# A change to a kernel

A Trainium2 kernel in raw Bass. Each change is traced through the code before it is run; then its result is given, and at the end why.

## The inputs

From the reference program:

~~~python
D_MODEL = 1024
BATCH = 1
SEQ = 512
DEPTH = 2
DEC_BATCH = 8
DEC_SEQ = 8
PAST_LEN = 2048
PAGE_SIZE = 128
N_A = DEPTH // 2
N_B = DEPTH - N_A
MEM_W = D_MODEL // 4
H_MEM = 4
MEM_HD = MEM_W // H_MEM
N_MEM = 256
RET_HD = 128
H_RET = (D_MODEL - MEM_W) // RET_HD
RET_W = H_RET * RET_HD
RET_CHUNK = 128
V_HD = 128
H_MLA = (D_MODEL - MEM_W) // V_HD
MLA_W = H_MLA * V_HD
Q_LORA = 384
KV_LORA = 256
NOPE = 128
ROPE = 64
Q_BLOCK = 128
D_FF = 4 * D_MODEL
ROPE_BASE = 10000.0
EPS = 1e-6
kernel_name = 'yoco_retention_mla_memory_decoder_step'
F32 = jnp.float32
~~~

The reference program's inputs, by name, type and shape:

~~~text
x_prompt: float32 [1, 512, 1024]
x_sample: float32 [8, 8, 1024]
mem_prompt: float32 [1, 256, 1024]
state_ret: float32 [1, 8, 6, 128, 128]
cache_mla: float32 [160, 128, 320]
cache_mem_k: float32 [2, 8, 256, 4, 64]
cache_mem_v: float32 [2, 8, 256, 4, 64]
page_table: int32 [8, 16]
a_norm1: float32 [1, 1024]
a_w_in: float32 [1, 1024, 3328]
a_w_out: float32 [1, 1024, 1024]
b_norm1: float32 [1, 1024]
b_w_in: float32 [1, 1024, 640]
b_q_norm: float32 [1, 384]
b_w_qb: float32 [1, 384, 1152]
b_w_out: float32 [1, 1024, 1024]
kv_norm: float32 [1024]
w_dkv: float32 [1024, 320]
kv_a_norm: float32 [256]
w_uk: float32 [6, 256, 128]
w_uv: float32 [6, 256, 128]
mem_norm: float32 [2, 1024]
w_mem_k: float32 [2, 1024, 256]
w_mem_v: float32 [2, 1024, 256]
mlp_norm: float32 [2, 1024]
w_up: float32 [2, 1024, 4096]
w_down: float32 [2, 4096, 1024]
final_norm: float32 [1024]
~~~

## The kernel

This version passes the check below. Parts that the changes do not touch are left out, as marked.

~~~python
from contextlib import ExitStack
import numpy as np
import concourse.bass as bass
from concourse import mybir
F32 = mybir.dt.float32
F32R = mybir.dt.float32r
I32 = mybir.dt.int32
ALU = mybir.AluOpType
ACT = mybir.ActivationFunctionType
AX = mybir.AxisListType.X
P = 128
D = 1024
KD = D // P
SEQ, NB, TS = 512, 8, 8
NS = NB * TS
ROWS = SEQ + NS
HALF = ROWS // 2
RT = SEQ // P
DEPTH = 2
H_MEM, MEM_HD, NMEM, MEM_W = 4, 64, 256, 256
H_RET, RET_W = 6, 768
H_MLA, Q_LORA, KV, NOPE, ROPE = 6, 384, 256, 128, 64
# ... lines 23 to 25 left out
NPAGES = PAST // PAGE
EPS = 1e-6
MLA_SCALE = float(NOPE + ROPE) ** -0.5
MEM_SCALE = float(MEM_HD) ** -0.5
# ... lines 30 to 38 left out
M_MEM = 0
M_Z = M_MEM + 4 * DEPTH
M_OUT = [0, 0]
M_MLP = [0, 0]
M_OUT[0] = M_Z + 2 + 4 * H_RET
# ... lines 44 to 47 left out
M_OUT[1] = M_QB + H_MLA + H_MLA // 2
# ... lines 49 to 52 left out
LAP = 2 * GROUP
G_A1, G_MEM, G_MLP, G_KVN, G_B1, G_FIN, G_BQ, G_KVA = 0, 8, 24, 40, 48, 56, 64, 67
N_GAIN = 69
BASE = 16512
TILE = ROWS * 4
ACTS = KD * TILE
A_RES = BASE
A_XH = A_RES + ACTS
A_XL = A_XH + ACTS
A_MH = A_XL + ACTS
A_ML = A_MH + ACTS
# ... lines 64 to 66 left out
A_KT = A_WL + NSPLIT * KD * P * 4
A_MROW = A_KT + DEPTH * 2 * NMEM * 4
A_IDENT = A_MROW + DEPTH * 2 * 512 * 4
A_ONES = A_IDENT + 512
A_GAIN = A_ONES + 512
A_VEC = A_GAIN + 288
A_RSTD = A_VEC + 256
A_SS = A_RSTD + TILE
# ... lines 75 to 80 left out
class Count:
    def __init__(self, sem):
        self.sem, self.n, self.lap, self.i, self.at = sem, 0, 0, None, 0
    def enter(self, i, lap):
        self.i, self.lap, self.at = i, lap, self.n
    def leave(self, laps):
        assert self.n - self.at == self.lap, (self.n - self.at, self.lap)
        self.n, self.i = self.at + laps * self.lap, None
    def value(self):
        return self.n if self.i is None else self.i * self.lap + self.n
def at(pos, i, lap=LAP):
    return pos if i is None else i * lap + pos
def halves(ap):
    return ap.rearrange("p (a b) -> p a b", a=2)
def build(nc, t, o):
    with ExitStack() as ctx:
        def sb(name, shape, dtype, where):
            size = int(np.prod(shape[1:])) * 4
            assert where >= BASE and where % 32 == 0 and where + size <= SB_END, (name, where, size)
            return nc.alloc_sbuf_tensor_at(name, shape, dtype, offset=where)
        def sem(name):
            return ctx.enter_context(nc.semaphore(name))
        res = sb("res", [P, KD, ROWS], F32, A_RES)
        xh = sb("xh", [P, KD, ROWS], F32R, A_XH)
        xl = sb("xl", [P, KD, ROWS], F32R, A_XL)
        mh = sb("mh", [P, KD, ROWS], F32R, A_MH)
        ml = sb("ml", [P, KD, ROWS], F32R, A_ML)
# ... lines 108 to 111 left out
        mrow = sb("mrow", [P, DEPTH, 2, 2 * MEM_W], F32, A_MROW)
        ident = sb("ident", [P, P], F32, A_IDENT)
        ones = sb("ones", [P, P], F32, A_ONES)
        gain = sb("gain", [P, N_GAIN], F32, A_GAIN)
        rstd = sb("rstd", [P, ROWS], F32, A_RSTD)
        ss = sb("ss", [P, ROWS], F32, A_SS)
        sq = sb("sq", [P, ROWS], F32, A_SQ)
        t1 = sb("t1", [P, ROWS], F32, A_T1)
        t2 = sb("t2", [P, ROWS], F32, A_T2)
        qm = sb("qm", [P, 2, ROWS], F32, A_QM)
        def area(start):
            where = [start]
            def take(name, shape, dtype=F32):
                w = where[0]
                where[0] += (int(np.prod(shape[1:])) * 4 + 31) // 32 * 32
# ... lines 127 to 133 stand in the diff
        takeA = area(A_FREE)
        ropeC = takeA("ropeC", [P, ROWS])
        ropeS = takeA("ropeS", [P, ROWS])
        maskA = takeA("maskA", [P, H_RET, P])
# ... lines 138 to 158 left out
        memT = sb("memT", [P, KD, NMEM], F32, z0)
# ... lines 160 to 172 left out
        for layer in range(DEPTH):
# ... lines 174 to 199 left out
        uv = sb("uv", [P, 2, H_MLA, P], F32, A_KT)
        CH = 8 * CKR * 4
        pages = [sb(f"pages{n}", [P, 2, 4, CKR], F32, (A_RAW + n * CH) if n < 2 else (A_XH + (n - 2) * CH)) for n in range(6)]
        cTs = [sb(f"cTs{n}", [P, 2, 3, CHUNK], F32, (A_ML, A_RAW + 2 * CH)[n]) for n in range(2)]
        S = sb("S", [P, PAST + NEW], F32, A_XH + 4 * CH)
        sPT = sb("sPT", [P, NPAGES, P], F32, A_RSTD)
# ... lines 206 to 219 stand in the diff
        dve_own, act_own, pool_own = sem("dve_own"), sem("act_own"), sem("pool_own")
        xT_ready = sem("xT_ready")
        xT_taken = sem("xT_taken")
        x_hi, x_lo = sem("x_hi"), sem("x_lo")
        sq_ready, sq_used = sem("sq_ready"), sem("sq_used")
# ... lines 225 to 231 stand in the diff
        me_sc, me_max, me_exp, me_norm = sem("me_sc"), sem("me_max"), sem("me_exp"), sem("me_norm")
        me_tr, me_pt, me_pv, me_hi, me_lo = sem("me_tr"), sem("me_pt"), sem("me_pv"), sem("me_hi"), sem("me_lo")
        ms_kc = [sem(f"ms_kc{n}") for n in range(4)]
        ms_vc = [sem(f"ms_vc{n}") for n in range(4)]
        ms_q, ms_tr, ms_kT = sem("ms_q"), sem("ms_tr"), sem("ms_kT")
        ms_sc, ms_max, ms_exp, ms_ptr, ms_pt, ms_pv, ms_o, ms_otr, ms_hi, ms_lo = (
            sem(f"ms_{n}") for n in ("sc", "max", "exp", "ptr", "pt", "pv", "o", "otr", "hi", "lo"))
        s0_in = sem("s0_in")
        s_out = sem("s_out")
        r_rows, r_act, r_dve, r_kv, r_os, r_state, r_o, r_osb = (
            sem(f"r_{n}") for n in ("rows", "act", "dve", "kv", "os", "state", "o", "osb"))
        r_cent, r_sq, r_var, r_std, r_mix, r_hi, r_lo = (
            sem(f"r_{n}") for n in ("cent", "sq", "var", "std", "mix", "hi", "lo"))
        b_in, uk_in, uk_tr, uk_T = sem("b_in"), sem("uk_in"), sem("uk_tr"), sem("uk_T")
        c_done = sem("c_done")
        c_tr, c_row = sem("c_tr"), sem("c_row")
        qa_hi, qa_lo, qr_ready = sem("qa_hi"), sem("qa_lo"), sem("qr_ready")
        ab_ps, ab_taken = sem("ab_ps"), sem("ab_taken")
# ... lines 250 to 260 stand in the diff
            return w[0:k * P, col:col + P].rearrange("(k p) n -> p k n", p=P)
        @block.sync
        def _(sp):
            def load(m, src, i=None, k=KD):
# ... lines 265 to 270 stand in the diff
                        load(M_MEM + 4 * layer + 2 * which + j, wcols(w[layer], P * j))
            wa = t["a_w_in"][0]
            for j in range(2):
                load(M_Z + j, wcols(wa, 4 * RET_W + P * j))
# ... lines 275 to 277 left out
            def out_and_mlp(layer, w_out):
                for j in range(KD):
                    load(M_OUT[layer] + j, wcols(w_out, P * j))
                m0 = M_MLP[layer]
                up, down = t["w_up"][layer], t["w_down"][layer]
                with sp.Fori(0, NGROUP) as i:
                    for j in range(GROUP):
                        load(m0 + j, up[:, bass.ds(i * (GROUP * P) + j * P, P)].rearrange("(k p) n -> p k n", p=P), i)
                    for j in range(KD):
                        load(m0 + GROUP + j, down[bass.ds(i * (GROUP * P), GROUP * P), P * j:P * j + P].rearrange("(k p) n -> p k n", p=P), i)
# ... lines 288 to 291 left out
            sp.wait_ge(wlo_ready, m - NRAW + 1)
            kr_w = t["w_dkv"][:, KV:CKR].rearrange("(k p) n -> p k n", p=P)
            for n in range(2):
                sp.dma_start(raw[:, m % NRAW, :, 64 * n:64 * n + 64], kr_w).then_inc(w_loaded[m % NRAW], 16)
# ... lines 296 to 300 left out
            for j in range(H_MLA // 2):
                m = M_QB + H_MLA + j
                sp.wait_ge(wlo_ready, m - NRAW + 1)
                for n in range(2):
                    c = (NOPE + ROPE) * (2 * j + n) + NOPE
                    sp.dma_start(raw[:, m % NRAW, 0:3, 64 * n:64 * n + 64],
# ... lines 307 to 312 stand in the diff
        for m in range(M_END):
            total[m % NRAW] += 32 if m in double else 16
            loaded_value[m] = total[m % NRAW]
        def k_tiles(m):
            return 3 if M_QB <= m < M_OUT[1] else KD
        @block.gpsimd
        def _(pool):
# ... lines 320 to 331 stand in the diff
                d = dst[:, :] if len(dst.shape) == 2 else dst[:, :, :]
                pool.dma_start(d, src).then_inc(consts_in, 16)
# ... lines 334 to 353 left out
            pool.wait_ge(kv_rows, 8)
# ... lines 355 to 368 left out
            pool.wait_ge(s_out, 32 * H_RET)
            pool.wait_ge(r_lo, H_RET)
# ... lines 371 to 373 left out
            pool.wait_ge(acc_ready, M_QB)
# ... lines 375 to 383 left out
            for c in range(2):
                pool.dma_start(uv[:, c, :, :], t["w_uv"][:, P * c:P * c + P, :].rearrange("h p n -> p h n")).then_inc(uv_in, 16)
            pool.wait_ge(table_in, 16)
            pool.wait_ge(acc_ready, M_OUT[1])
            for n in range(16):
# ... lines 389 to 427 stand in the diff
                pe.wait_ge(sq_used, squares)
# ... lines 429 to 438 stand in the diff
                    for kk in range(2):
                        for r in range(2):
                            last = pe.transpose(ps[:, b, 256 * kk + P * r:256 * kk + P * r + P],
                                                memrow[:, r, P * (2 * n + kk):P * (2 * n + kk) + P], ident[:, :])
                elif n < 4 + KD:
                    for r in range(RT):
                        last = pe.transpose(ps[:, b, P * r:P * r + P], xrow[:, r, P * (n - 4):P * (n - 4) + P], ident[:, :])
                else:
                    for kk in range(KD):
# ... lines 448 to 453 stand in the diff
                for j in range(4):
# ... lines 455 to 462 stand in the diff
                for r in range(2):
# ... lines 464 to 472 stand in the diff
                if k == 0:
                    pe.wait_ge(acc_free, M_OUT[layer])
# ... lines 475 to 506 left out
            def mem_samples(layer, side):
                mb, bank = mem[layer], 4
                kc, vc, kcT, qb = mb["kc"], mb["vc"], mb["kcT"], mb["qblk"]
                def keys(b):
# ... lines 511 to 513 left out
                    elif layer == 0:
                        pe.wait_ge(std_ready, 2)
                        pe.wait_ge(kv_rows, 8)
# ... lines 517 to 555 left out
                G = 2 * layer
# ... lines 557 to 579 left out
            def ret_rows(h):
                zq, zk, zv = (z[:, h % 2, x, :] for x in range(3))
                pe.wait_ge(acc_free, M_Z + 2 + 4 * h + 3)
# ... lines 583 to 625 left out
            for h in range(1, H_RET):
                for part in range(4):
                    z_tile(h, part)
                    (ret_rows, ret_kv, ret_out, ret_var)[part](h - 1)
            last_head = (ret_rows, ret_kv, ret_out, ret_var)
            for k in range(12):
# ... lines 632 to 642 stand in the diff
                m0, h0 = M_MLP[layer], GROUP * NGROUP * layer
                def group(i, base):
                    for j in range(GROUP):
                        dense(m0 + base + j, tiles(xh), tiles(xl), i=i, k=KD,
                              ready=(x_lo, lambda kk: x0 + kk + 1) if j == 0 else None)
                    for j in range(KD):
                        dense(m0 + base + GROUP + j, tiles(mh), tiles(ml), i=i, k=KD,
# ... lines 650 to 656 stand in the diff
            stats(34)
            for j in range(5):
                dense(M_BIN + j, tiles(mh), tiles(ml), ready=(mem_lo, lambda kk: 16 + kk + 1) if j == 0 else None)
# ... lines 660 to 665 left out
            def turn(n):
# ... lines 667 to 672 left out
                if n <= RT:
                    rows = P if n < RT else NS
                    for c in range(2):
                        pe.transpose(ps[0:rows, bank, P * c:P * c + P], cT[:, c, P * n:P * n + rows], ident[:, :])
                    pe.transpose(ps[0:rows, bank, 2 * P:2 * P + 64], krT[0:64, P * n:P * n + rows], ident[0:64, 0:64]).then_inc(c_tr, 1)
# ... lines 678 to 701 left out
            def p_scores(n):
# ... lines 703 to 705 left out
                if n >= 3:
                    pe.wait_ge(p_exp, n - 2)
# ... lines 708 to 713 left out
            def p_values(i):
                pe.wait_ge(p_pt, H_MLA * (i + 1))
# ... lines 716 to 724 left out
            for n in range(UNITS_P):
# ... lines 726 to 728 left out
                if n >= 2:
                    pe.wait_ge(p_pt, n - 1)
# ... lines 731 to 737 left out
            pe.wait_ge(l_q, 1)
            def l_transposes(n, bb):
# ... lines 740 to 742 left out
                if x >= 2:
                    pe.wait_ge(l_evA, x - 1)
                    pe.wait_ge(l_evB, x - 1)
                s = 3 * (x % 2)
                pg = pages[n % 6]
# ... lines 748 to 752 left out
            def l_scores(n):
                pair = n // 4
                pe.wait_ge(l_evA, 2 * n + 2)
                pe.wait_ge(l_evB, 2 * n + 2)
                if n >= 2:
                    pe.wait_ge(l_S, n - 1)
                if pair and n % 4 == 0:
                    pe.wait_ge(l_newS, pair)
                if pair and n % 4 == 1:
                    pe.wait_ge(l_ol, pair)
# ... lines 763 to 769 left out
            def l_back(pair):
                pe.wait_ge(l_o, pair + 1)
# ... lines 772 to 777 left out
            for pair in range(4):
# ... lines 779 to 788 left out
                pe.wait_ge(l_S, 4 * pair + 3)
# ... lines 790 to 802 left out
                pe.wait_ge(l_evA, sets)
                pe.wait_ge(l_evB, sets)
                pe.wait_ge(l_exp, pair + 1)
# ... lines 806 to 809 left out
                pe.transpose(ps[0:NEW, 5, 0:P], S[:, PAST:PAST + NEW], ident[:, :]).then_inc(l_ptr, 1)
                pe.wait_ge(l_S, 4 * pair + 4)
                for kt in range(NPAGES):
                    if kt % 4 == 0:
# ... lines 814 to 821 stand in the diff
                              start=False, stop=True)
                last.then_inc(l_pv, 1)
            l_back(3)
            pe.wait_ge(l_ol, 4)
            pe.wait_ge(uv_in, 32)
            for h in range(H_MLA):
                if h >= 2:
                    pe.wait_ge(uv_lo, h - 1)
                for half in range(2):
                    for c in range(2):
# ... lines 832 to 848 stand in the diff
            own = Count(act_own)
            def do(ins, count=own):
                ins.then_inc(count.sem, 1)
                count.n += 1
# ... lines 853 to 859 stand in the diff
                if m >= 2 or i is not None:
                    act.wait_ge(acc_ready, at(m - 1, i))
                k = k_tiles(m)
                do(f(wh[:, m % 2, 0:k, :], raw[:, m % NRAW, 0:k, :], ACT.Copy), C[whi_ready])
            def squares(src, n=ROWS):
                if C[sq_ready].n:
                    act.wait_ge(sq_used, C[sq_ready].n)
                do(f(sq[:, 0:n], src, ACT.Square), C[sq_ready])
            def root(nth, width, out, n=HALF):
                act.wait_ge(ss_ps, nth)
                if n == HALF:
                    do(f(halves(out), ps[:, 4:6, 0:HALF], ACT.Sqrt, bias=EPS, scale=1.0 / width), C[std_ready])
                else:
# ... lines 873 to 899 stand in the diff
                    act.wait_ge(me_max, u0 + k + 1)
                    v = 16 * (k % 2)
                    if k >= 2:
                        act.wait_ge(me_tr, u0 + k - 1)
                    for b in range(2):
                        do(f(mb["E"][:, k % 2, b, :], ps[:, k % 2, 256 * b:256 * b + 256], ACT.Exp,
                             bias=vec[:, v + 4 + b:v + 5 + b], scale=MEM_SCALE, accum_out=vec[:, v + 8 + b:v + 9 + b]),
# ... lines 907 to 917 left out
            def mem_samples(layer, side):
# ... lines 919 to 926 left out
                def heads(G):
                    g = G % 2
                    act.wait_ge(ms_otr, G + 1)
                    for a in range(2):
                        for j in range(2):
                            src = ps[64 * a:64 * a + 64, 7, P * j:P * j + P].rearrange("p (b h t) -> p b h t", b=4, h=H_MEM)[:, :, 2 * j + a, :]
                            dst = mh[64 * a:64 * a + 64, 6 + j, SEQ + 32 * g:SEQ + 32 * g + 32].rearrange("p (b t) -> p b t", b=4)
                            do(f(dst, src, ACT.Copy), C[ms_hi])
                G = 2 * layer
# ... lines 936 to 966 left out
            def z_tile(h, part):
                m = M_Z + 2 + 4 * h + part
                w_head(m + 1)
                if part == 3:
                    act.wait_ge(acc_free, m + 1)
# ... lines 972 to 982 left out
            def out_and_mlp(layer, g_next):
                for j in range(KD):
                    w_head(M_OUT[layer] + j + 1)
                    act.wait_ge(acc_free, M_OUT[layer] + j + 1)
                    squares(res[:, j, :])
                    head(xh[:, j, :], res[:, j, :], G_MLP + 8 * layer + j, C[x_hi])
                root((3, 7)[layer], D, rstd[:, :])
                m0 = M_MLP[layer]
                def group(base, i=None):
                    last = i is None
                    for j in range(GROUP):
                        w_head(m0 + base + j + 1, i)
                        act.wait_ge(acc_free, at(m0 + base + j + 1, i))
                        do(f(t2[:, :], t1[:, :], ACT.Square))
                        do(f(mh[:, j, :], t2[:, :], ACT.Copy), C[h_hi])
                    for j in range(KD):
                        m = m0 + base + GROUP + j
                        if m + 1 < M_END:
                            w_head(m + 1, i)
                        if last:
                            act.wait_ge(acc_free, m + 1)
# ... lines 1004 to 1009 stand in the diff
                    group(0, i)
                for c in (own, C[whi_ready], C[h_hi]):
                    c.leave(NGROUP - 1)
                group(LAP * (NGROUP - 1))
# ... lines 1014 to 1018 left out
            for m in range(M_KV, M_QB):
                w_head(m + 1)
                act.wait_ge(acc_free, m + 1)
# ... lines 1022 to 1033 left out
            def p_exponentials(n):
                if n >= RT * H_MLA:
                    return
                keys, v = P * (n // H_MLA + 1), 16 * (n % 3)
                act.wait_ge(p_max, n + 1)
                if n >= 3:
                    act.wait_ge(p_tr, n - 2)
                do(f(mE[:, n % 3, 0:keys], ps[:, n % 3, 0:keys], ACT.Exp, bias=vec[:, v + 1:v + 2], scale=MLA_SCALE,
                     accum_out=vec[:, v + 2:v + 3]), C[p_exp])
            p_exponentials(0)
# ... lines 1044 to 1054 stand in the diff
                if n >= 2:
                    act.wait_ge(l_sc, n - 1)
                s = 3 * (x % 2)
                do(f(cTs[n % 2][:, bb, 0, :], ps[:, s, :], ACT.Copy))
# ... lines 1059 to 1061 left out
            for pair in range(4):
# ... lines 1063 to 1074 left out
                    l_ev(4 * pair + 4, 1)
                act.wait_ge(l_max, pair + 1)
                do(f(S[:, :], S[:, :], ACT.Exp, bias=vec[:, 33:34], scale=MLA_SCALE, accum_out=vec[:, 34:35]), C[l_exp])
            w_head(M_OUT[1])
            for h in range(H_MLA):
# ... lines 1080 to 1090 stand in the diff
            def do(ins, count=own):
# ... lines 1092 to 1101 stand in the diff
                k = k_tiles(m)
                do(tt(wl[:, m % 2, 0:k, :], raw[:, m % NRAW, 0:k, :], wh[:, m % 2, 0:k, :].bitcast(F32), ALU.subtract), C[wlo_ready])
            def tail(dst, src, g, hi, count):
                do(stt(dst, src, gain[:, g:g + 1], hi.bitcast(F32), ALU.mult, ALU.subtract), count)
            def add_squares(first, n=ROWS):
                dve.wait_ge(sq_ready, C[sq_used].n + 1)
                if first is None:
                    do(tt(ss[:, 0:n], ss[:, 0:n], sq[:, 0:n], ALU.add), C[sq_used])
                else:
                    if first:
                        dve.wait_ge(ss_ps, first)
                    do(copy(ss[:, 0:n], sq[:, 0:n]), C[sq_used])
            def invert(nth, out):
                dve.wait_ge(std_ready, nth)
                do(dve.reciprocal(out, out))
# ... lines 1117 to 1151 stand in the diff
                w_tail(M_Z + j + 1)
                scaled(M_Z + j, qm[:, j, :], rstd[:, :])
            def mem_queries(layer):
# ... lines 1155 to 1181 left out
            def mem_samples(layer, side):
# ... lines 1183 to 1206 left out
                G = 2 * layer
# ... lines 1208 to 1244 left out
            def ret_kv(h):
# ... lines 1246 to 1251 left out
                for half in range(2):
                    part = s0[:, 4 * half:4 * half + 4, :]
# ... lines 1254 to 1264 left out
            def z_tile(h, part):
                m = M_Z + 2 + 4 * h + part
                w_tail(m + 1)
                dst = z[:, h % 2, part, :]
                if part < 2:
                    dve.wait_ge(acc_ready, m + 1)
# ... lines 1271 to 1291 left out
            def add_residual(m, j, i=None):
                dve.wait_ge(acc_ready, at(m + 1, i))
                do(tt(halves(res[:, j, :]), halves(res[:, j, :]), acc(m), ALU.add), C[acc_free])
            def out_and_mlp(layer, g_next):
                for j in range(KD):
# ... lines 1297 to 1299 left out
                    dve.wait_ge(x_hi, C[x_lo].n + 1)
# ... lines 1301 to 1303 left out
                def group(base, i=None):
                    last = i is None
                    for j in range(GROUP):
                        m = m0 + base + j
                        w_tail(m + 1, i)
                        dve.wait_ge(acc_ready, at(m + 1, i))
                        do(stt(halves(t1[:, :]), acc(m), 0.0, halves(rstd[:, :]), ALU.max, ALU.mult), C[acc_free])
                        dve.wait_ge(h_hi, at(h0 + base // 2 + j + 1, i, GROUP))
                        do(tt(ml[:, j, :], t2[:, :], mh[:, j, :].bitcast(F32), ALU.subtract), C[h_lo])
                    for j in range(KD):
# ... lines 1314 to 1317 left out
                        if last:
                            add_squares((3, 7)[layer] if j == 0 else None)
                            if g_next is not None:
                                dve.wait_ge(x_hi, C[x_lo].n + 1)
# ... lines 1322 to 1330 left out
            for kk in range(KD):
                if kk == 1:
                    invert(4, rstd[:, :])
                dve.wait_ge(mem_hi, 16 + kk + 1)
                tail(ml[:, kk, :], res[:, kk, :], G_B1 + kk, mh[:, kk, :], C[mem_lo])
            def rotary(m, out, r, signal):
                dve.wait_ge(acc_ready, m + 1)
# ... lines 1338 to 1375 left out
            for k in range(12):
                mem_step(1, k)
                if k <= RT:
                    rows = P if k < RT else NS
# ... lines 1380 to 1397 left out
            def p_maxima(n):
                if n >= RT * H_MLA:
                    return
                i, v = n // H_MLA, 16 * (n % 3)
                dve.wait_ge(p_sc, n + 1)
                last = ps[:, n % 3, P * i:P * i + P]
                do(tt(last, last, diag[:, :], ALU.add))
                do(dve.reduce_max(vec[:, v:v + 1], ps[:, n % 3, 0:P * (i + 1)], AX))
                do(ts(vec[:, v + 1:v + 2], vec[:, v:v + 1], -MLA_SCALE, None, ALU.mult), C[p_max])
            def p_outputs(i):
                dve.wait_ge(p_pv, i + 1)
                for c, h0, nh, bank, col in P_PARTS:
                    do(copy(ql[:, c, h0:h0 + nh, P * i:P * i + P], ps[:, bank, col:col + P * nh].rearrange("p (h r) -> p h r", r=P)),
                       C[p_o] if (c, h0, nh, bank, col) == P_PARTS[-1] else own)
            p_maxima(0)
# ... lines 1413 to 1423 stand in the diff
            def l_ev(n, bb):
                x = 2 * n + bb
# ... lines 1426 to 1431 left out
            for pair in range(4):
# ... lines 1433 to 1439 left out
                dve.wait_ge(l_S, 4 * pair + 4)
# ... lines 1441 to 1445 left out
                dve.wait_ge(l_exp, pair + 1)
# ... lines 1447 to 1452 left out
                dve.wait_ge(l_pv, pair + 1)
                do(ts(sO[:, :], ps[:, 7, 0:KV], vec[:, 35:36], None, ALU.mult), C[l_o])
                dve.wait_ge(l_otr, pair + 1)
                for bb in range(2):
                    b = 2 * pair + bb
                    for c in range(2):
                        do(copy(ql[:, c, :, SEQ + TS * b:SEQ + TS * b + TS],
                                ps[:, 7, 256 + P * c + 64 * bb:256 + P * c + 64 * bb + H_MLA * TS].rearrange("p (h t) -> p h t", t=TS)),
                           C[l_ol] if bb and c else own)
            w_tail(M_OUT[1])
            for h in range(H_MLA):
# ... lines 1464 to 1476 stand in the diff
        pos = np.concatenate([np.arange(SEQ), np.tile(PAST + np.arange(TS), NB)]).astype(f)
        inv = (f(10000.0) ** (-np.arange(half, dtype=f) / f(half))).astype(f)
# ... lines 1479 to 1528 left out
~~~

## The check

Each version is built for the chip and then run in the instruction-level simulator with its race detector on. The run must end, and the outputs must be finite and agree with the reference within bounds. A version can fail by a data race, a semaphore race, a deadlock, NaN or inf, wrong values, a read of memory that it has not written, or a refusal by the build. The simulator fills memory that was never written with NaN and refuses most reads of bytes that still belong to an earlier tile. The race detector takes semaphore waits and drains, with what follows from them, as order. Queue order serves between TensorE's matmuls and transposes, except in the row-tile case below; on another engine it does not order a compute instruction's write after an earlier compute instruction's read, whatever the distance. It also counts as data races, when nothing orders them, two engines on one PSUM bank and 32-partition quadrant, reads included; two matmuls from different row tiles of one tiling mode into one bank and quadrant; and two Pool instructions in which different Q7 cores both read or both write the same 16 partitions, the cores being counted from each operand's start partition. A wait on an engine's compute instruction covers its earlier compute instructions. Most reads of SBUF or PSUM bytes last written under another tensor's name are refused, padding included.

## Change 1, to the kernel above

~~~diff
--- before.py
+++ after.py
@@ -127,7 +127,7 @@
                 return sb(name, shape, dtype, w)
             take.where = where
             return take
-        take = area(A_MH)
+        take = area(A_XH)
         xrow = take("xrow", [P, RT, D])
         xsrow = take("xsrow", [NS, D])
         memrow = take("memrow", [P, 2, D])
@@ -206,14 +206,14 @@
         sPTn = sb("sPTn", [NEW, P], F32, A_RSTD + NPAGES * P * 4)
         sO = sb("sO", [P, KV], F32, A_QM)
         table = sb("table", [1, NB * NPAGES], I32, A_QM + 2 * TILE - 512)
-        ytmp = sb("ytmp", [P, KD, ROWS], F32, A_MH)
-        yrow = [sb(f"yrow{n}", [P, D], F32, A_XH + n * D * 4) for n in range(RT + 1)]
+        ytmp = sb("ytmp", [P, KD, ROWS], F32, A_XH)
+        yrow = [sb(f"yrow{n}", [P, D], F32, A_MH + n * D * 4) for n in range(RT + 1)]
         vec = sb("vec", [P, 64], F32, A_VEC)
         ps = ctx.enter_context(nc.psum_tensor("ps", [P, 8, 512], F32))
         def acc(m, n=HALF):
             return ps[:, 2 * (m % 2):2 * (m % 2) + 2, 0:n]
         consts_in = sem("consts_in")
-        x_in = sem("x_in")
+        mem_in, x_in, gain_in = sem("mem_in"), sem("x_in"), sem("gain_in")
         w_loaded = [sem(f"w_loaded{s}") for s in range(NRAW)]
         whi_ready, wlo_ready = sem("whi_ready"), sem("wlo_ready")
         acc_ready, acc_free = sem("acc_ready"), sem("acc_free")
@@ -225,7 +225,6 @@
         h_hi, h_lo = sem("h_hi"), sem("h_lo")
         ss_ps, std_ready = sem("ss_ps"), sem("std_ready")
         mem_hi, mem_lo = sem("mem_hi"), sem("mem_lo")
-        kv_tile = sem("kv_tile")
         kv_rows_ps, kv_rows = sem("kv_rows_ps"), sem("kv_rows")
         out_dma = sem("out_dma")
         gate_tanh = sem("gate_tanh")
@@ -250,11 +249,12 @@
         p_sc, p_max, p_exp, p_norm, p_tr, p_pt, p_pv, p_o = (
             sem(f"p_{n}") for n in ("sc", "max", "exp", "norm", "tr", "pt", "pv", "o"))
         pg_in = [sem(f"pg_in{n}") for n in range(6)]
+        l_pg = sem("l_pg")
         uv_in, table_in = sem("uv_in"), sem("table_in")
         l_q, l_tr, l_evA, l_evB, l_sc, l_S, l_new, l_newS, l_max, l_exp, l_ptr, l_pt, l_pv, l_o, l_otr, l_ol = (
             sem(f"l_{n}") for n in ("q", "tr", "evA", "evB", "sc", "S", "new", "newS", "max", "exp", "ptr", "pt", "pv", "o", "otr", "ol"))
         uv_ps, uv_hi, uv_lo = sem("uv_ps"), sem("uv_hi"), sem("uv_lo")
-        y_ready, y_tr, y_row_act, y_row_dve = sem("y_ready"), sem("y_tr"), sem("y_row_act"), sem("y_row_dve")
+        y_ready, y_rms, y_inv, y_tr, y_row_act, y_row_dve = sem("y_ready"), sem("y_rms"), sem("y_inv"), sem("y_tr"), sem("y_row_act"), sem("y_row_dve")
         block = ctx.enter_context(nc.Block())
         n_out = [0]
         def wcols(w, col, k=KD):
@@ -265,6 +265,9 @@
                 if m >= NRAW or i is not None:
                     sp.wait_ge(wlo_ready, at(m - NRAW + 1, i))
                 sp.dma_start(raw[:, m % NRAW, 0:k, :], src).then_inc(w_loaded[m % NRAW], 16)
+            sp.dma_start(ident[:, :], t["c_ident"]).then_inc(mem_in, 16)
+            for n in range(2):
+                sp.dma_start(memrow[:, n, :], t["mem_prompt"][0, P * n:P * n + P, :]).then_inc(mem_in, 16)
             for layer in range(DEPTH):
                 for which, w in enumerate((t["w_mem_k"], t["w_mem_v"])):
                     for j in range(2):
@@ -307,6 +310,12 @@
                                  wq[:, c:c + 64].rearrange("(k p) n -> p k n", p=P)).then_inc(w_loaded[m % NRAW], 16)
             sp.wait_ge(l_pv, 4)
             out_and_mlp(1, t["b_w_out"][0])
+            for n in range(RT + 1):
+                sp.wait_ge(y_row_dve, n + 1)
+                sp.wait_ge(y_row_act, n + 1)
+                dst = o["y_p"][0, P * n:P * n + P, :] if n < RT else o["y_s"].rearrange("b t d -> (b t) d")
+                sp.dma_start(dst, yrow[n][0:P if n < RT else NS, :]).then_inc(out_dma, 16)
+                n_out[0] += 1
         loaded_value = {}
         double = {M_KV + 2} | {M_QB + H_MLA + j for j in range(H_MLA // 2)}
         total = [0] * NRAW
@@ -320,12 +329,10 @@
             def put(dst, src):
                 pool.dma_start(dst, src).then_inc(out_dma, 16)
                 n_out[0] += 1
-            for n in range(2):
-                pool.dma_start(memrow[:, n, :], t["mem_prompt"][0, P * n:P * n + P, :]).then_inc(x_in, 16)
-            for n in range(RT):
-                pool.dma_start(xrow[:, n, :], t["x_prompt"][0, P * n:P * n + P, :]).then_inc(x_in, 16)
-            pool.dma_start(xsrow[:, :], t["x_sample"].rearrange("b t d -> (b t) d")).then_inc(x_in, 16)
-            for dst, name in ((ident, "c_ident"), (gain, "gains"), (ones, "c_ones"), (ropeC, "c_ropeC"), (ropeS, "c_ropeS"),
+            pool.dma_start(gain[:, :], t["gains"]).then_inc(gain_in, 16)
+            pool.dma_start(ones[:, :], t["c_ones"]).then_inc(gain_in, 16)
+            pool.wait_ge(xT_ready, 4)
+            for dst, name in ((ropeC, "c_ropeC"), (ropeS, "c_ropeS"),
                               (qdec, "c_qdec"), (kdec, "c_kdec"), (blkq, "c_blkq"), (blkv, "c_blkv"),
                               (maskA, "c_maskA"), (maskS, "c_maskS"), (cent, "c_cent")):
                 src = t[name]
@@ -389,39 +396,35 @@
                 if n == 2:
                     pool.wait_ge(p_o, 4)
                 if n >= 6:
-                    pool.wait_ge(l_pv, (n - 6) // 4 + 1)
+                    pool.wait_ge(l_pg, n - 5)
                 for bb in range(2):
                     for g in range(4):
                         e = (2 * (n // 4) + bb) * NPAGES + 4 * (n % 4) + g
                         page = pool.value_load(table[0:1, e:e + 1], min_val=0, max_val=t["cache_mla"].shape[0] - 1)
                         pool.dma_start(pages[n % 6][:, bb, g, :],
                                        t["cache_mla"][bass.ds(page, 1), :, :].rearrange("a p n -> p (a n)")).then_inc(pg_in[n % 6], 16)
-            for n in range(RT + 1):
-                pool.wait_ge(y_row_dve, n + 1)
-                pool.wait_ge(y_row_act, n + 1)
-                if n < RT:
-                    put(o["y_p"][0, P * n:P * n + P, :], yrow[n][:, :])
-                else:
-                    put(o["y_s"].rearrange("b t d -> (b t) d"), yrow[n][0:NS, :])
             pool.wait_ge(out_dma, 16 * n_out[0])
         @block.tensor
         def _(pe):
             mm = pe.matmul
-            def dense(m, hi, lo, n=HALF, i=None, ready=None, k=None):
-                pe.wait_ge(wlo_ready, at(m + 1, i))
-                if m >= 2 or i is not None:
-                    pe.wait_ge(acc_free, at(m - 1, i))
+            def dense(m, hi, lo, n=HALF, i=None, ready=None, k=None, part=None):
                 k = k or k_tiles(m)
+                part = part or range(k)
+                if 0 in part:
+                    pe.wait_ge(wlo_ready, at(m + 1, i))
+                    if m >= 2 or i is not None:
+                        pe.wait_ge(acc_free, at(m - 1, i))
                 s = m % NSPLIT
                 cols = (0,) if n != HALF else (0, HALF)
-                for kk in range(k):
+                for kk in part:
                     if ready is not None:
                         pe.wait_ge(ready[0], ready[1](kk))
                     for nth, (w, x) in enumerate(((wh, hi), (wh, lo), (wl, hi))):
                         for c, col in enumerate(cols):
                             last = mm(ps[:, 2 * (m % 2) + c, 0:n], w[:, s, kk, :], x(kk, col, n),
                                       start=(kk == 0 and nth == 0), stop=(kk == k - 1 and nth == 2))
-                last.then_inc(acc_ready, 1)
+                if k - 1 in part:
+                    last.then_inc(acc_ready, 1)
             def tiles(a):
                 return lambda kk, col, n: a[:, kk, col:col + n]
             def stats(squares):
@@ -429,10 +432,11 @@
                 for c in range(2):
                     last = mm(ps[:, 4 + c, 0:HALF], ones[:, :], ss[:, HALF * c:HALF * c + HALF], start=True, stop=True)
                 last.then_inc(ss_ps, 1)
-            pe.wait_ge(consts_in, 16 * 12)
-            pe.wait_ge(x_in, 16 * 7)
+            pe.wait_ge(mem_in, 16 * 3)
             for n in range(4 + KD + 1):
                 b = n % 8
+                if n == 4:
+                    pe.wait_ge(x_in, 16 * (RT + 1))
                 if n >= 8:
                     pe.wait_ge(xT_taken, n - 7)
                 if n < 4:
@@ -448,6 +452,7 @@
                         last = pe.transpose(ps[:, b, NS * kk:NS * kk + NS], xsrow[:, P * kk:P * kk + P], ident[0:NS, 0:NS])
                 last.then_inc(xT_ready, 1)
             pe.wait_ge(xT_taken, 4 + KD + 1)
+            pe.wait_ge(gain_in, 16 * 2)
             pe.wait_ge(sq_used, KD)
             mm(ps[:, 4, 0:NMEM], ones[:, :], ss[:, 0:NMEM], start=True, stop=True).then_inc(ss_ps, 1)
             for layer in range(DEPTH):
@@ -455,8 +460,7 @@
                     dense(M_MEM + 4 * layer + j, lambda kk, col, n: mh[:, kk, NMEM * layer:NMEM * layer + n],
                           lambda kk, col, n: ml[:, kk, NMEM * layer:NMEM * layer + n], n=NMEM,
                           ready=(mem_lo, lambda kk: 8 * layer + kk + 1))
-            for m in range(8):
-                pe.wait_ge(kv_tile, 1)
+            def kv_to_rows(m):
                 if m >= 2:
                     pe.wait_ge(kv_rows, m - 1)
                 src = kT[:, m // 4, m % 2, :] if m % 4 < 2 else vT[:, 2 * (m // 4) + m % 2, :]
@@ -464,9 +468,10 @@
                     last = pe.transpose(ps[:, 6 + m % 2, P * r:P * r + P], src[:, P * r:P * r + P], ident[:, :])
                 last.then_inc(kv_rows_ps, 1)
             stats(2 * KD)
-            xrdy = (x_lo, lambda kk: kk + 1)
-            dense(M_Z, tiles(xh), tiles(xl), ready=xrdy)
-            dense(M_Z + 1, tiles(xh), tiles(xl))
+            for j in range(2):
+                dense(M_Z + j, tiles(xh), tiles(xl), ready=(x_lo, lambda kk: kk + 1) if j == 0 else None)
+                for m in range(4 * j, 4 * j + 4):
+                    kv_to_rows(m)
             UNITS = 2 * RT
             def mem_step(layer, k):
                 mb, u0 = mem[layer], UNITS * layer
@@ -632,11 +637,14 @@
                 mem_step(0, k)
                 if k % 3 == 2:
                     last_head[k // 3](H_RET - 1)
-            def out_and_mlp(layer, ready, value):
-                pe.wait_ge(ready, value)
+            def out_and_mlp(layer, ready):
                 pe.wait_ge(me_lo, RT * (layer + 1))
                 pe.wait_ge(ms_lo, 2 * (layer + 1))
-                for j in range(KD):
+                heads = (ready, lambda kk: min(kk + 1, H_RET))
+                for part in (range(H_RET - 1), range(H_RET - 1, KD)):
+                    for j in range(2):
+                        dense(M_OUT[layer] + j, tiles(mh), tiles(ml), ready=heads, part=part)
+                for j in range(2, KD):
                     dense(M_OUT[layer] + j, tiles(mh), tiles(ml))
                 x0 = (8, 24)[layer]
                 stats((24, 45)[layer])
@@ -650,7 +658,7 @@
                               ready=(h_lo, lambda kk: at(h0 + base // 2 + kk + 1, i, GROUP)) if j == 0 else None)
                 with pe.Fori(0, NGROUP) as i:
                     group(i, 0)
-            out_and_mlp(0, r_lo, H_RET)
+            out_and_mlp(0, r_lo)
             stats(32)
             for j in range(3):
                 dense(M_KV + j, tiles(xh), tiles(xl), ready=(x_lo, lambda kk: 16 + kk + 1) if j == 0 else None)
@@ -814,8 +822,10 @@
                         pe.wait_ge(l_pt, 5 * pair + kt // 4 + 1)
                     pg = pages[(4 * pair + kt // 4) % 6]
                     for bb in range(2):
-                        mm(ps[64 * bb:64 * bb + 64, 7, 0:KV], sPT[:, kt, 64 * bb:64 * bb + 64], pg[:, bb, kt % 4, 0:KV],
-                           start=(kt == 0), stop=False)
+                        last = mm(ps[64 * bb:64 * bb + 64, 7, 0:KV], sPT[:, kt, 64 * bb:64 * bb + 64], pg[:, bb, kt % 4, 0:KV],
+                                  start=(kt == 0), stop=False)
+                    if kt % 4 == 3:
+                        last.then_inc(l_pg, 1)
                 pe.wait_ge(l_pt, 5 * pair + 5)
                 for bb in range(2):
                     last = mm(ps[64 * bb:64 * bb + 64, 7, 0:KV], sPTn[:, 64 * bb:64 * bb + 64], crow[0:NS, RT, 0:KV],
@@ -832,17 +842,21 @@
                         last = mm(ps[:, 2 * (h % 2) + half, 0:HALF], uv[:, c, h, :],
                                   ql[:, c, h, HALF * half:HALF * half + HALF], start=(c == 0), stop=(c == 1))
                 last.then_inc(uv_ps, 1)
-            out_and_mlp(1, uv_lo, H_MLA)
-            stats(53)
+            out_and_mlp(1, uv_lo)
+            pe.wait_ge(sq_used, 53)
+            for r in range(RT + 1):
+                rows = P if r < RT else NS
+                last = mm(ps[0:rows, 7, 64 * r:64 * r + 64], ss[:, P * r:P * r + rows], ones[:, 0:64], start=True, stop=True)
+            last.then_inc(ss_ps, 1)
             pe.wait_ge(acc_free, M_END)
             pe.wait_ge(y_ready, KD)
             for n in range(2 * (RT + 1)):
                 r, g = n // 2, n % 2
                 rows = P if r < RT else NS
-                if n >= 4:
-                    pe.wait_ge((y_row_dve, y_row_act)[g], r - 1)
+                if n >= 7:
+                    pe.wait_ge((y_row_dve, y_row_act)[(n - 7) % 2], (n - 7) // 2 + 1)
                 for j in range(4):
-                    last = pe.transpose(ps[0:rows, n % 4, P * j:P * j + P], ytmp[:, 4 * g + j, P * r:P * r + rows], ident[:, :])
+                    last = pe.transpose(ps[0:rows, n % 7, P * j:P * j + P], ytmp[:, 4 * g + j, P * r:P * r + rows], ident[:, :])
                 last.then_inc(y_tr, 1)
         @block.scalar
         def _(act):
@@ -853,7 +867,7 @@
                 act.wait_ge(count.sem, count.value())
             C = {s: Count(s) for s in (whi_ready, x_hi, sq_ready, h_hi, std_ready, mem_hi, kv_rows, gate_tanh, me_exp, me_pt,
                                        me_hi, ms_exp, ms_pt, ms_hi, r_act, r_os, r_osb, r_sq, r_std, r_hi, qa_hi,
-                                       p_exp, p_pt, l_evA, l_S, l_exp, uv_hi, y_row_act)}
+                                       p_exp, p_pt, l_evA, l_S, l_exp, uv_hi, y_ready, y_rms, y_row_act)}
             f = act.activation
             def w_head(m, i=None):
                 act.wait_ge(w_loaded[m % NRAW], at(loaded_value[m], i, 16 * LAP // NRAW))
@@ -873,27 +887,30 @@
                     do(f(out, ps[:, 4, 0:n], ACT.Sqrt, bias=EPS, scale=1.0 / width), C[std_ready])
             def head(dst, src, g, count):
                 do(f(dst, src, ACT.Copy, scale=gain[:, g:g + 1]), count)
-            w_head(0)
+            for n in range(RT):
+                act.dma_start(xrow[:, n, :], t["x_prompt"][0, P * n:P * n + P, :]).then_inc(x_in, 16)
+            act.dma_start(xsrow[:, :], t["x_sample"].rearrange("b t d -> (b t) d")).then_inc(x_in, 16)
+            act.wait_ge(gain_in, 16 * 2)
             for kk in range(KD):
                 act.wait_ge(xT_taken, kk // 2 + 1)
                 squares(memT[:, kk, :], NMEM)
+                head(mh[:, kk, 0:NMEM], memT[:, kk, :], G_MEM + kk, C[mem_hi])
+            w_head(0)
+            root(1, D, rstd[:, 0:NMEM], NMEM)
+            for kk in range(KD):
+                head(mh[:, kk, NMEM:2 * NMEM], memT[:, kk, :], G_MEM + KD + kk, C[mem_hi])
             act.wait_ge(xT_taken, 4 + KD + 1)
-            for layer in range(DEPTH):
-                for kk in range(KD):
-                    head(mh[:, kk, NMEM * layer:NMEM * layer + NMEM], memT[:, kk, :], G_MEM + 8 * layer + kk, C[mem_hi])
-                if layer == 0:
-                    root(1, D, rstd[:, 0:NMEM], NMEM)
             for m in range(M_MEM, M_Z):
                 w_head(m + 1)
                 squares(res[:, m, :])
                 head(xh[:, m, :], res[:, m, :], G_A1 + m, C[x_hi])
-            for m in range(M_Z):
-                act.wait_ge(kv_rows_ps, m + 1)
-                col = MEM_W * (m % 4 // 2) + P * (m % 2)
-                do(f(mrow[:, m // 4, :, col:col + P], ps[:, 6 + m % 2, 0:2 * P].rearrange("p (r d) -> p r d", r=2), ACT.Copy), C[kv_rows])
             root(2, D, rstd[:, :])
-            w_head(M_Z + 1)
-            w_head(M_Z + 2)
+            for j in range(2):
+                w_head(M_Z + j + 1)
+                for m in range(4 * j, 4 * j + 4):
+                    act.wait_ge(kv_rows_ps, m + 1)
+                    col = MEM_W * (m % 4 // 2) + P * (m % 2)
+                    do(f(mrow[:, m // 4, :, col:col + P], ps[:, 6 + m % 2, 0:2 * P].rearrange("p (r d) -> p r d", r=2), ACT.Copy), C[kv_rows])
             def mem_step(layer, k):
                 mb, u0 = mem[layer], 2 * RT * layer
                 if k < 2 * RT:
@@ -1004,6 +1021,8 @@
                             squares(res[:, j, :])
                             if g_next is not None:
                                 head(xh[:, j, :], res[:, j, :], g_next + j, C[x_hi])
+                            else:
+                                do(f(ytmp[:, j, :], res[:, j, :], ACT.Copy, scale=gain[:, G_FIN + j:G_FIN + j + 1]), C[y_ready])
                 with act.Fori(0, NGROUP - 1) as i:
                     for c, lap in ((own, GROUP), (C[whi_ready], LAP), (C[h_hi], GROUP)):
                         c.enter(i, lap)
@@ -1044,11 +1063,11 @@
             p_exponentials(1)
             for n in range(RT * H_MLA):
                 i, h = n // H_MLA, n % H_MLA
-                p_exponentials(n + 2)
                 act.wait_ge(p_tr, n + 1)
                 if h == 0 and i >= 2:
                     act.wait_ge(p_pv, i - 1)
                 do(f(mPT[:, i % 2, 0:i + 1, h, :], ps[:, 3 + n % 2, 0:P * (i + 1)].rearrange("p (j r) -> p j r", r=P), ACT.Copy), C[p_pt])
+                p_exponentials(n + 2)
             def l_ev(n, bb):
                 x = 2 * n + bb
                 act.wait_ge(l_tr, x + 1)
@@ -1080,11 +1099,14 @@
                 act.wait_ge(uv_ps, h + 1)
                 do(f(halves(mh[:, h, :]), ps[:, 2 * (h % 2):2 * (h % 2) + 2, 0:HALF], ACT.Copy), C[uv_hi])
             out_and_mlp(1, None)
-            root(8, D, rstd[:, :])
+            act.wait_ge(ss_ps, 8)
+            do(f(vec[:, 48:48 + RT], ps[:, 7, 0:64 * RT:64], ACT.Sqrt, bias=EPS, scale=1.0 / D))
+            do(f(vec[0:NS, 48 + RT:49 + RT], ps[0:NS, 7, 64 * RT:64 * RT + 1], ACT.Sqrt, bias=EPS, scale=1.0 / D), C[y_rms])
+            act.wait_ge(y_inv, 1)
             for r in range(RT + 1):
                 rows = P if r < RT else NS
                 act.wait_ge(y_tr, 2 * r + 2)
-                do(f(yrow[r][0:rows, 512:D], ps[0:rows, (2 * r + 1) % 4, :], ACT.Copy), C[y_row_act])
+                do(f(yrow[r][0:rows, 512:D], ps[0:rows, (2 * r + 1) % 7, :], ACT.Copy, scale=vec[0:rows, 56 + r:57 + r]), C[y_row_act])
         @block.vector
         def _(dve):
             own = Count(dve_own)
@@ -1092,10 +1114,10 @@
                 ins.then_inc(count.sem, 1)
                 count.n += 1
                 dve.wait_ge(count.sem, count.value())
-            C = {s: Count(s) for s in (wlo_ready, acc_free, xT_taken, sq_used, mem_lo, x_lo, kv_tile, h_lo,
+            C = {s: Count(s) for s in (wlo_ready, acc_free, xT_taken, sq_used, mem_lo, x_lo, h_lo,
                                        me_max, me_norm, me_lo, ms_q, ms_kT, ms_max, ms_o, ms_lo, r_dve, r_state, r_mix, r_lo,
                                        c_done, c_row, qa_lo, qr_ready, uk_T, ab_taken, p_max, p_norm, p_o,
-                                       l_q, l_evB, l_newS, l_max, l_pt, l_o, l_ol, uv_lo, y_ready, y_row_dve)}
+                                       l_q, l_evB, l_newS, l_max, l_pt, l_o, l_ol, uv_lo, y_inv, y_row_dve)}
             tt, stt, ts, copy = dve.tensor_tensor, dve.scalar_tensor_tensor, dve.tensor_scalar, dve.tensor_copy
             def w_tail(m, i=None):
                 dve.wait_ge(whi_ready, at(m + 1, i))
@@ -1117,35 +1139,39 @@
             def scaled(m, out, r, count=None):
                 dve.wait_ge(acc_ready, m + 1)
                 do(tt(halves(out), acc(m), halves(r), ALU.mult), C[acc_free])
-            for n in range(4 + KD + 1):
+            for n in range(4):
                 dve.wait_ge(xT_ready, n + 1)
-                if n < 4:
-                    do(copy(memT[:, 2 * n:2 * n + 2, :], ps[:, n % 8, :].rearrange("p (k r) -> p k r", k=2)), C[xT_taken])
-                elif n < 4 + KD:
+                do(copy(memT[:, 2 * n:2 * n + 2, :], ps[:, n, :].rearrange("p (k r) -> p k r", k=2)), C[xT_taken])
+            def memory_tail(layer, kk):
+                dve.wait_ge(mem_hi, KD * layer + kk + 1)
+                c = NMEM * layer
+                tail(ml[:, kk, c:c + NMEM], memT[:, kk, :], G_MEM + 8 * layer + kk, mh[:, kk, c:c + NMEM], C[mem_lo])
+            dve.wait_ge(gain_in, 16 * 2)
+            for kk in range(KD):
+                add_squares(None if kk else 0, NMEM)
+                memory_tail(0, kk)
+            for n in range(4, 4 + KD + 1):
+                dve.wait_ge(xT_ready, n + 1)
+                if n < 4 + KD:
                     do(copy(res[:, n - 4, 0:SEQ], ps[:, n % 8, :]), C[xT_taken])
                 else:
                     do(copy(res[:, :, SEQ:ROWS], ps[:, n % 8, :].rearrange("p (k r) -> p k r", k=KD)), C[xT_taken])
-                if n == 4 + KD:
+                if n == 5:
                     w_tail(0)
-                if 4 <= n < 4 + KD:
-                    add_squares(0 if n == 4 else None, NMEM)
-            for layer in range(DEPTH):
-                for kk in range(KD):
-                    dve.wait_ge(mem_hi, 8 * layer + kk + 1)
-                    c = NMEM * layer
-                    tail(ml[:, kk, c:c + NMEM], memT[:, kk, :], G_MEM + 8 * layer + kk, mh[:, kk, c:c + NMEM], C[mem_lo])
-                if layer == 0:
-                    invert(1, rstd[:, 0:NMEM])
+            invert(1, rstd[:, 0:NMEM])
             for m in range(M_MEM, M_Z):
                 w_tail(m + 1)
+                if m < 4:
+                    memory_tail(1, 2 * m)
+                    memory_tail(1, 2 * m + 1)
                 dve.wait_ge(acc_ready, m + 1)
                 dst = kT[:, m // 4, m % 2, :] if m % 4 < 2 else vT[:, 2 * (m // 4) + m % 2, :]
                 do(tt(dst, ps[:, 2 * (m % 2), 0:NMEM], rstd[:, 0:NMEM], ALU.mult), C[acc_free])
                 add_squares(1 if m == 0 else None)
                 dve.wait_ge(x_hi, m + 1)
                 tail(xl[:, m, :], res[:, m, :], G_A1 + m, xh[:, m, :], C[x_lo])
-            do(dve.memset(t1[:, 0:1], 0.0), C[kv_tile])
             invert(2, rstd[:, :])
+            dve.wait_ge(consts_in, 16 * 9)
             do(tt(ropeC[:, :], ropeC[:, :], rstd[:, :], ALU.mult))
             do(tt(ropeS[:, :], ropeS[:, :], rstd[:, :], ALU.mult))
             for j in range(2):
@@ -1413,11 +1439,11 @@
             p_maxima(1)
             for n in range(RT * H_MLA):
                 i, v = n // H_MLA, 16 * (n % 3)
-                p_maxima(n + 2)
                 dve.wait_ge(p_exp, n + 1)
                 do(dve.reciprocal(vec[:, v + 3:v + 4], vec[:, v + 2:v + 3]))
                 e = mE[:, n % 3, 0:P * (i + 1)]
                 do(ts(e, e, vec[:, v + 3:v + 4], None, ALU.mult), C[p_norm])
+                p_maxima(n + 2)
                 if i and n % H_MLA == 2:
                     p_outputs(i - 1)
             p_outputs(RT - 1)
@@ -1464,13 +1490,13 @@
                 dve.wait_ge(uv_hi, h + 1)
                 do(tt(halves(ml[:, h, :]), ps[:, 2 * (h % 2):2 * (h % 2) + 2, 0:HALF], halves(mh[:, h, :].bitcast(F32)), ALU.subtract), C[uv_lo])
             out_and_mlp(1, None)
-            invert(8, rstd[:, :])
-            for kk in range(KD):
-                do(stt(ytmp[:, kk, :], res[:, kk, :], gain[:, G_FIN + kk:G_FIN + kk + 1], rstd[:, :], ALU.mult, ALU.mult), C[y_ready])
+            dve.wait_ge(y_rms, 1)
+            do(dve.reciprocal(vec[:, 56:56 + RT], vec[:, 48:48 + RT]))
+            do(dve.reciprocal(vec[0:NS, 56 + RT:57 + RT], vec[0:NS, 48 + RT:49 + RT]), C[y_inv])
             for r in range(RT + 1):
                 rows = P if r < RT else NS
                 dve.wait_ge(y_tr, 2 * r + 1)
-                do(copy(yrow[r][0:rows, 0:512], ps[0:rows, 2 * r % 4, :]), C[y_row_dve])
+                do(ts(yrow[r][0:rows, 0:512], ps[0:rows, 2 * r % 7, :], vec[0:rows, 56 + r:57 + r], None, ALU.mult), C[y_row_dve])
 def constants():
     f = np.float32
     def rope_tables(half, heads):
~~~

### Trace

**Step 1. The hunks, in order.**
- xrow, xsrow, memrow move from A_MH to A_XH. ytmp moves to A_XH and yrow to A_MH.
- New semaphores: mem_in, gain_in, l_pg, y_rms, y_inv. kv_tile is removed.
- SP loads ident and memrow first, and stores y rows last.
- Pool loads gain and ones, waits `xT_ready` 4, then loads nine constants. The page wait becomes `l_pg`.
- `dense` gains `part`. PE's first wait becomes mem_in, then x_in at n=4. The kv transposes become `kv_to_rows`, interleaved with M_Z.
- PE `out_and_mlp` drops its blanket wait and runs the first two tiles in two parts with per-kk waits.
- l_pg is raised every four kt. The last statistic goes to bank 7 by rows. Final transposes use seven banks.
- ACT issues the x DMAs, reorders the memory heads, writes ytmp, and scales yrow. `p_exponentials(n + 2)` moves later.
- DVE reorders likewise; the final `invert(8)` becomes two [P, small] reciprocals.

**Step 2. Staging at A_XH.** xrow takes 16384 bytes, xsrow 4096, memrow 8192: 28672 in all, covering xh (18432) and 10240 bytes of xl. ACT's first xh write follows `act.wait_ge(xT_taken, 4 + KD + 1)`, so every transpose has been read out. xl follows x_hi. The early mh heads no longer lie on staging bytes. Nothing is left open here.

**Step 3. Start-up counts.** mem_in gets 3 x 16, x_in 5 x 16 from ACT, gain_in 2 x 16. All waits ask for the full total. PE n=8 writes bank 0 after xT_taken 1; n=12 writes bank 4 after xT_taken 5, the fifth copy, which is n=4. Can `w_tail(0)` at n=5 stall? It needs whi_ready 1 from `w_head(0)`, which ACT issues before `root(1, ...)`; root needs ss_ps 1, which needs xT_taken 13. No cycle. The squares handshake runs sq_ready 1..8 against sq_used 1..8, and `mem_hi` kk+1 is raised in the same trip.

**Step 4. Memory layer 1.** `memory_tail(1, 2 * m)` for m 0..3 raises mem_lo to 16 by m=3. Dense 4 needs 9..16. ACT raises mem_hi 9..16 before its m loop. It closes.

**Step 5. Removed kv_tile.** kT and vT are read in `kv_to_rows` after `stats(2 * KD)`, which waits sq_used 16. The sixteenth add follows the m=7 multiply on DVE, and each DVE `do` waits for itself. PE, `dense(M_Z + 1)` needs wlo_ready 10, from `w_tail(9)`, whose `w_head(9)` precedes ACT's first four row copies. It runs.

**Step 6. Constants.** Pool lists nine names; DVE waits `consts_in, 16 * 9` before ropeC. Other engines' later work hangs on scaled M_Z through acc_free. The readers in left-out lines are not visible.

**Step 7. `part` within one layer.** j=0 and j=1 have opposite m % 2, so they use banks 0,1 and 2,3, and neither `start` clears the other's bits. `0 in part` guards the first waits and `k - 1 in part` gives one acc_ready per tile. `range(5)` then `range(5, 8)` covers kk 0..7. For j=1, wlo_ready M_OUT+2 depends on acc_ready M_OUT, already met.

**Step 8. What did the dropped `pe.wait_ge(ready, value)` protect in layer 1?** Before, PE waited uv_lo 6 there. Now `heads` asks `min(kk + 1, H_RET)`, so 1 at kk=0, 5 at kk=4, 6 from kk=5. That matches mh and ml rows. But PSUM must be checked too. The uv loop just before writes `ps[:, 2 * (h % 2) + half, 0:HALF]`: h=4 fills banks 0,1 and h=5 fills banks 2,3. Its own wait `if h >= 2: uv_lo, h - 1` leaves PE knowing only uv_lo >= 4 after h=5.

ACT reads h with `act.wait_ge(uv_ps, h + 1)` and copies those banks to mh. DVE reads them again in the subtract that raises uv_lo. So banks of h=4 are free only at uv_lo 5, those of h=5 at uv_lo 6.

Next PE issues dense M_OUT[1], kk=0, into `ps[:, 2 * (m % 2) + c, 0:n]` with start=True. Its waits:
- uv_lo 1: already known.
- wlo_ready M_OUT[1]+1: raised by `w_tail(M_OUT[1])`, which DVE runs before its uv loop.
- acc_free M_OUT[1]-1: an earlier tile.
- me_lo 8 and ms_lo 4: layer 1 memory attention.

None reaches uv_lo 5 or 6. If M_OUT[1] is even, kk=0 overwrites banks 0,1 of h=4; if odd, banks 2,3 of h=5, known unread by no wait. Either parity collides. The kk=4 wait on uv_lo 5 comes after four kk slices have been written.

The PSUM page of the Trainium skill says a TensorE write and an ACT or DVE read of one bank and quadrant at once is an error that the hardware does not arbitrate. Tile j=1 has weaker cover still: its wlo_ready M_OUT[1]+2 comes after DVE's uv loop, so it is ordered. Tile j=0 is not. The race follows directly from the printed lines.

**Step 9. Layer 0.** Tile 0 waits r_lo 1..6 by kk. Whether the retention code uses banks 0..3 in its last steps lies in left-out lines; no claim is made.

**Step 10. Pages.** Load n reuses the slot of n-6 and waits l_pg n-5, which is the increment of group n-6. n=6 waits 1, n=15 waits 10. Correct.

**Step 11. Reordered p_ steps.** DVE `p_maxima(n + 2)` after p_norm n, ACT exp n+2 after p_pt n: both rest on PE's `p_scores(n + 2)`, whose own wait in printed lines is only for p_exp n. No cycle appears.

**Step 12. Ending.** ytmp overlays xh exactly; ACT writes it after acc_free of the down tiles, after all up tiles. Bank 7 holds 5 x 64 = 320 columns, and transposes use n % 7, so it stays clear. n=7 waits y_row_dve 1 (bank 0), n=8 y_row_act 1 (bank 1), n=9 y_row_dve 2 (bank 2). DVE r=4 reads 8 % 7 = 1, ACT r=4 reads 2. vec rows 0..63 of columns 52 and 60 are the only ones read there. yrow is written after y_tr, so mh and ml are finished.

**Step 13. Weighing.** One fault stands: the first output tile of layer 1 is expected to write PSUM banks holding an uv product that ACT and DVE have yet to read. No wait orders it on any schedule, so the race detector should name it; wrong values would be only a consequence. The forecast is a data race.

Verdict before the run: it fails with a data race (chance of passing: 4 in 100).

### Result

The version failed with a data race.

~~~text
PsumBankConflict: PSUM bank conflict (core 0): Activation READ(ps) and the earlier PE WRITE(ps) both use PSUM bank 2, partitions 0-31, and nothing orders them: the earlier instruction is PE instruction #7043 and engine Activation is only synchronized with PE instructions through #7038.
Prior Instruction I-8101 :  PE Matmult out=[dt.float32@ps_set+1024:[[4096, 128], [1, 288]]] in=[dt.float32r@mh_52_set:[[4608, 128], [1, 288]], dt.float32r@wl_56_set+1024:[[2048, 128], [1, 128]]] start_tensor_calc=False stop_tensor_calc=False tile_size=(128, 128) tile_position=(0, 0) 
Current Instruction I-11083 : ACT Activation wait:S[uv_ps]>=6 out=[dt.float32r@mh_52_set+2880:[[4608, 128], [1, 576]]] in=[dt.float32@ps_set+1024:[[4096, 128], [512, 2], [1, 288]], 0, 1, 0] func=ActivationFunctionType.Copy  update:S[uv_hi]++1
~~~

## Trying a fix

Step 8 found this. PE #7043 is tile `M_OUT[1]` in bank 2 (`ps_set+1024`, 512 columns a bank); the Activation with `uv_ps` >= 6 copies h=5 to `mh` at +2880 (5 x 576). Separate banks for the uv products keep the split `part` and its per-kk waits.

~~~diff
--- before.py
+++ after.py
@@ -840,5 +840,5 @@
                 for half in range(2):
                     for c in range(2):
-                        last = mm(ps[:, 2 * (h % 2) + half, 0:HALF], uv[:, c, h, :],
+                        last = mm(ps[:, 4 + 2 * (h % 2) + half, 0:HALF], uv[:, c, h, :],
                                   ql[:, c, h, HALF * half:HALF * half + HALF], start=(c == 0), stop=(c == 1))
                 last.then_inc(uv_ps, 1)
@@ -1098,5 +1098,5 @@
             for h in range(H_MLA):
                 act.wait_ge(uv_ps, h + 1)
-                do(f(halves(mh[:, h, :]), ps[:, 2 * (h % 2):2 * (h % 2) + 2, 0:HALF], ACT.Copy), C[uv_hi])
+                do(f(halves(mh[:, h, :]), ps[:, 4 + 2 * (h % 2):6 + 2 * (h % 2), 0:HALF], ACT.Copy), C[uv_hi])
             out_and_mlp(1, None)
             act.wait_ge(ss_ps, 8)
@@ -1489,5 +1489,5 @@
             for h in range(H_MLA):
                 dve.wait_ge(uv_hi, h + 1)
-                do(tt(halves(ml[:, h, :]), ps[:, 2 * (h % 2):2 * (h % 2) + 2, 0:HALF], halves(mh[:, h, :].bitcast(F32)), ALU.subtract), C[uv_lo])
+                do(tt(halves(ml[:, h, :]), ps[:, 4 + 2 * (h % 2):6 + 2 * (h % 2), 0:HALF], halves(mh[:, h, :].bitcast(F32)), ALU.subtract), C[uv_lo])
             out_and_mlp(1, None)
             dve.wait_ge(y_rms, 1)
~~~

The uv products and both their readers move to banks 4 to 7, apart from the output tiles in 0 to 3. `l_ol` 4 and the earlier `l_` waits likely cover the old readers of banks 4 to 7; some lie in left-out lines. The later statistic follows `uv_lo` 6. No count or space changes. A second fault in the reworked ending, hidden until now, is the main risk. Chance of passing: 85 in 100.

The patched version stopped with an error in the simulator.

~~~text
RuntimeError: Attempt to update semaphore #129 out_dma but it's being used by a software dma
~~~

### A second try, on top of the first

The first try's cause stands: the conflict in bank 2 is gone, and a fault that it hid shows. The new message names `out_dma`, which Pool's software DMAs raise in `put`. Change 1 moved the y stores from Pool to SP and let them raise `out_dma` too: `sp.dma_start(dst, yrow[n][0:P if n < RT else NS, :]).then_inc(out_dma, 16)`. SP's DMAs are hardware DMAs, so the simulator refuses the update. The SP stores need a semaphore of their own and must leave `n_out`, or Pool's last wait would never be met. SP then waits for its RT + 1 = 5 stores, 80 in all. Moving the stores back to Pool would undo the change. The DMA semaphores `mem_in`, `x_in` and `gain_in` have one issuing engine each in printed lines.

~~~diff
--- before.py
+++ after.py
@@ -227,5 +227,5 @@
         mem_hi, mem_lo = sem("mem_hi"), sem("mem_lo")
         kv_rows_ps, kv_rows = sem("kv_rows_ps"), sem("kv_rows")
-        out_dma = sem("out_dma")
+        out_dma, y_out = sem("out_dma"), sem("y_out")
         gate_tanh = sem("gate_tanh")
         me_sc, me_max, me_exp, me_norm = sem("me_sc"), sem("me_max"), sem("me_exp"), sem("me_norm")
@@ -315,6 +315,6 @@
                 sp.wait_ge(y_row_act, n + 1)
                 dst = o["y_p"][0, P * n:P * n + P, :] if n < RT else o["y_s"].rearrange("b t d -> (b t) d")
-                sp.dma_start(dst, yrow[n][0:P if n < RT else NS, :]).then_inc(out_dma, 16)
-                n_out[0] += 1
+                sp.dma_start(dst, yrow[n][0:P if n < RT else NS, :]).then_inc(y_out, 16)
+            sp.wait_ge(y_out, 16 * (RT + 1))
         loaded_value = {}
         double = {M_KV + 2} | {M_QB + H_MLA + j for j in range(H_MLA // 2)}
~~~

Each of the two semaphores is now raised by one kind of DMA. Pool waits for its own `put` stores and SP for its five, so these outputs land before the end. One semaphore more should fit, with #129 in the message. The run had already reached SP's stores, past the output tiles. What remains is a fault in the last row tiles or a mismatch in values, both judged unlikely. Chance of passing: 88 in 100.

The patched version passed the check.

The second run confirms both cures in the simulator: uv banks 4 to 7 end the race, and `y_out` ends the refusal; the patched version was not run on a chip. The first run had already tested the bank move without `y_out`. The first forecast guessed, with "likely", at left-out readers of banks 4 to 7; the pass fits it. No order is added before the output tiles, and the split stays. The second try's "#129" did not show room for it, because the code creates 102 more semaphores after `out_dma`; the build and the pass show that one more fits. Moving the stores back to Pool would have undone only that part of change 1.

## Why change 1 failed

Two engines on one PSUM bank and quadrant need an order, reads included: the PSUM page of the Trainium skill and the check both say so. Before the change `pe.wait_ge(ready, value)` with `uv_lo` 6 gave that order, because DVE's last subtract follows ACT's last copy.

The second fault has its own rule, shown by the first try's message: the simulator refused SP's update of a semaphore that Pool's software DMAs use, while it takes the repeated updates by Pool's own DMAs. The DMA page says that DMAs issued from GpSimd are software-generated and those from SP hardware-generated. Before the change Pool's `put` issued the y stores too, so they raised `out_dma` from Pool.

A chip could give wrong values from the first fault: the collision is not arbitrated, and the matmul could overwrite h=5 before it is copied (not run). No run here shows what a chip would do with the second.

The trace in hindsight. The forecast was right, and step 8 decided it: it set `uv_lo` 4 after h=5 against 1 at kk=0 and followed both parities; the message shows the odd one. Its words "weaker cover still" for tile j=1 are wrong: the wait for `wlo_ready` M_OUT[1]+2 puts that tile after both uv loops, so its cover is the stronger one, as the same sentence goes on to conclude.

Step 13's "One fault stands" was one short. Step 1 noted that SP now stores the y rows, but no step asked which semaphore those stores raise or that Pool's DMAs raise it too; the first try's run showed that as the second fault.

Steps 6 and 9 left constant readers and retention banks to left-out lines. The patched version keeps the start-up reordering, the split `dense` and, apart from the `y_out` count, the new ending, so its pass settles those doubts for the simulator only.

To carry over. When one wait on a producer's last value is split into per-slice waits on SBUF operands, check whether the old wait also kept the destination PSUM banks from being overwritten while other engines still read them. When a DMA moves to another engine, check which other engines' DMAs raise its semaphore.
